# One trunk layer: four gated sequence mixers, output projection and gated feed-forward

A Trainium2 kernel in Tile, and a series of changes to it. Each change is traced through the code, then its result is given.

`trunk` normalises 256 tokens, projects them in four rounds of weight blocks, runs four mixers (`mixer_da`, `mixer_ml`, `mixer_gl`, `mixer_s5`), gates and merges them, and then applies an output projection and a feed-forward part. Each fp32 weight block that `weights` takes is loaded into a `raw` slot and split by ScalarE and VectorE into a rounded `whi` and a remainder `wlo`; TensorE sums three products per block in PSUM banks. The mixers are generators that `gates` advances a few steps after each gate unit, so their instructions interleave with the weight stream. The `ada` columns are row sums; those of `v` = 2, 3 and 4 are drawn by `take_ada` from the list `todo` at chosen points. Tagged pools with fixed slot counts hold all tiles, and dependences recorded in code order, together with slot releases, order the engines.

## The kernel

This version passes the check below. Parts that the changes do not touch are left out, as marked.

~~~python
import math
from contextlib import ExitStack
import numpy as np
import concourse.bass as bass
import concourse.tile as tile
from concourse import mybir
from concourse._compat import with_exitstack
F32 = mybir.dt.float32
F32R = mybir.dt.float32r
I32 = mybir.dt.int32
AF = mybir.ActivationFunctionType
ALU = mybir.AluOpType
AX = mybir.AxisListType
PSUM = bass.MemoryType.PSUM
DRAM = bass.MemoryType.DRAM
P = 128
SEQ = 256
D = 2048
NK = D // P
HID = 5632
NJ = HID // P
EPS = 1e-6
LAM_INIT = 0.8 - 0.6 * math.exp(-0.3 * 0)
ROUNDS = (4, 4, 4, 4)
CH = 1024
NB = 4
NR = 3
NF4 = 15
NA = 4
HP = 300
SER = 3
AW = (0,1)*6
NPRE = 1
AR = (0.5, 0.5, 0.5, 0.5)
AB = 1
NATIVE = ()
S5R = (0.67, 0.67, 0.67, 0.67)
NLEAD = 4
GROUPS = ("gl_r", "gl_v", "da_q", "da_k", "da_v", "s5_u", "ml_q", "ml_k", "ml_v", "ml_o", "gl_qk")
TOKEN_MAJOR = ("da_v", "ml_v", "ml_o", "gl_v", "gl_r")
NEG = -1.0e30
MAGIC = 12582912.0
TWO_PI = 2.0 * math.pi
PI_LO = 3.1415925
VP = {}
# ... lines 46 to 50 left out
VPW = _o
@with_exitstack
def trunk(ctx: ExitStack, tc: tile.TileContext, A: dict, out: bass.AP, dbg=None):
    nc = tc.nc
    ve, se, te, sy = nc.vector, nc.scalar, nc.tensor, nc.sync
    def tt(o, a, b, op):
        return ve.tensor_tensor(out=o, in0=a, in1=b, op=op)
    def ts(o, a, s1, s2, op0, op1=None):
        if op1 is None:
            return ve.tensor_scalar(out=o, in0=a, scalar1=s1, scalar2=None, op0=op0)
        return ve.tensor_scalar(out=o, in0=a, scalar1=s1, scalar2=s2, op0=op0, op1=op1)
    def stt(o, a, s, b, op0, op1, accum=None):
        return ve.scalar_tensor_tensor(out=o, in0=a, scalar=s, in1=b, op0=op0, op1=op1, accum_out=accum)
    def act(o, i, f, bias=None, scale=None, accum=None):
        kw = {}
        if bias is not None:
            kw["bias"] = bias
        if scale is not None:
            kw["scale"] = scale
        if accum is not None:
            kw["accum_out"] = accum
        return se.activation(out=o, in_=i, func=f, **kw)
    def mm(o, l, r, start, stop):
        return te.matmul(o, lhsT=l, rhs=r, start=start, stop=stop, skip_group_check=True)
    def tap(name, ap):
        if dbg is not None and name in dbg:
            sy.dma_start(dbg[name], ap)
    MUL, ADD, SUB, MAX, MIN = ALU.mult, ALU.add, ALU.subtract, ALU.max, ALU.min
    cp = ctx.enter_context(tc.tile_pool(name="cp", bufs=1))
    ring = ctx.enter_context(tc.tile_pool(name="ring", bufs=1))
    hxp = ctx.enter_context(tc.tile_pool(name="hxp", bufs=NK))
    pmm = ctx.enter_context(tc.tile_pool(name="pmm", bufs=4, space=PSUM))
    pmx = ctx.enter_context(tc.tile_pool(name="pmx", bufs=2, space=PSUM))
    ps5 = ctx.enter_context(tc.tile_pool(name="ps5", bufs=1, space=PSUM))
    def mmtile():
        return pmm.tile([P, 512], F32, name="mmt", tag="mmt")
    def mxtile():
        return pmx.tile([P, 512], F32, name="mxt", tag="mxt")
    early = [None]
    def load(src, ada=False):
        if ada and early[0] is not None:
            raw = early[0].tile([P, 2048], F32, name="raw0", tag="raw0", bufs=NA)
        else:
            raw = ring.tile([P, 2048], F32, name="raw", tag="raw", bufs=NR)
        w = src.shape[-1]
        sy.dma_start(raw[:, :w], src)
        return raw[:, :w]
    def split(raw, pool=None, nb=NB):
        pool = pool or ring
        parts = []
        for h in range(0, raw.shape[-1], CH):
            s = raw[:, h : min(h + CH, raw.shape[-1])]
            n = s.shape[-1]
            hi = pool.tile([P, CH], F32R, name="whi", tag="whi", bufs=nb)
            lo = pool.tile([P, CH], F32R, name="wlo", tag="wlo", bufs=nb)
            se.copy(hi[:, :n], s)
            tt(lo[:, :n], s, hi[:, :n].bitcast(F32), SUB)
            parts.append((hi, lo))
        def get(off, width):
            hi, lo = parts[off // CH]
            o = off % CH
            return hi[:, o : o + width], lo[:, o : o + width]
        return get
    def weights(src, pool=None, nb=NB):
        return split(load(src), pool, nb)
    cb = cp.tile([P, D], F32, name="cb")
    vp = cp.tile([P, VPW], F32, name="vp")
    ones = cp.tile([P, P], F32, name="ones")
    ve.memset(ones, 1.0)
    epst = cp.tile([P, 1], F32, name="epst")
    ve.memset(epst, EPS)
    def V(name):
        a, b = VP[name]
        return vp[:, a:b]
    mixers = ExitStack()
    f4 = mixers.enter_context(tc.tile_pool(name="f4", bufs=NF4))
    first = ExitStack()
    fp = first.enter_context(tc.tile_pool(name="fp", bufs=1))
    early[0] = fp
    def f4t(name):
        return f4.tile([P, 4, 256], F32, name=name, tag="f4")
    for q in range(2):
        t = f4t("crow").rearrange("p a b -> p (a b)")
        sy.dma_start(t[0:1, :], A["c_row"][:, q * 1024 : q * 1024 + 1024])
        for b in range(2):
            ps = mmtile()
            mm(ps, ones[0:1, :], t[0:1, b * 512 : b * 512 + 512], True, True)
            c = q * 1024 + b * 512
            act(cb[:, c : c + 512], ps, AF.Silu)
    ada = cp.tile([P, 96], F32, name="ada")
    def ada_tile(v, j):
        raw = load(A["ada"][v, j], ada=True)
        col = ada[:, v * 16 + j : v * 16 + j + 1]
        stt(raw, raw, 1.0, cb, MUL, MUL, accum=col)
        if v > 1 and j == 15:
            tt(ada[:, v * 16 : v * 16 + 16], ada[:, v * 16 : v * 16 + 16], vp[:, v * 16 : v * 16 + 16], ADD)
    todo = [(v, j) for v in (2, 3, 4) for j in range(NK)]
    def take_ada(n):
        for _ in range(n):
            if todo:
                ada_tile(*todo.pop(0))
    for j in range(NPRE):
        ada_tile(0, j)
        ada_tile(1, j)
    sy.dma_start(vp, A["vp"])
    xq = []
    for q in range(4):
        t = f4t(f"xT{q}")
        sy.dma_start(t, A["xT"][:, 4 * q : 4 * q + 4, :])
        xq.append(t)
    pss = mxtile()
    for q in range(4):
        sq = f4t("sq")
        act(sq, xq[q], AF.Square)
        for k in range(4):
            mm(pss[:, :256], ones, sq[:, k, :], q == 0 and k == 0, q == 3 and k == 3)
    rb = fp.tile([P, 256], F32, name="rb")
    act(rb, pss[:, :256], AF.Sqrt, bias=epst, scale=1.0 / D)
    ve.reciprocal(out=rb, in_=rb)
    amul = cp.tile([P, 32], F32, name="amul")
    hx = []
    def chunks():
        for j in range(NK):
# ... lines 174 to 179 left out
            t = hxp.tile([P, 512], F32R, name="hx", tag="hx")
# ... lines 181 to 189 left out
    def mm3(o, whl, xhl, start, stop):
        wh, wl = whl
        mm(o, wh, xhl[:, 0:256], start, False)
        mm(o, wh, xhl[:, 256:512], False, False)
        mm(o, wl, xhl[:, 0:256], False, stop)
    def mm3t(o, whl, xhl, tok, start, stop):
        wh, wl = whl
        xh = xhl[:, tok * P : tok * P + P]
        xl = xhl[:, 256 + tok * P : 256 + tok * P + P]
        mm(o, xh, wh, start, False)
        mm(o, xh, wl, False, False)
        mm(o, xl, wh, False, stop)
    proj = {}
    held = {"gl_r": [mxtile(), mxtile()],
            "gl_v": [ps5.tile([P, 512], F32, name="hs0", tag="ys"), ps5.tile([P, 512], F32, name="hs1", tag="bu")]}
    small = cp.tile([P, 256], F32, name="small")
    def group_mm(gname, banks, get, ks, f, l):
        for b in range(2):
            if gname in TOKEN_MAJOR:
                for i, (o, k) in enumerate(ks):
                    mm3t(banks[b], get(o * 512, 512), hx[k], b, f and i == 0, l and i == len(ks) - 1)
            else:
                for n in range(2):
                    for i, (o, k) in enumerate(ks):
                        mm3(banks[b][:, n * 256 : n * 256 + 256], get(o * 512 + (2 * b + n) * P, P),
                            hx[k], f and n == 0 and i == 0, l and i == len(ks) - 1)
    def group_out(gname, banks, first):
        if first:
            proj[gname] = f4t(gname)
        flat = proj[gname].rearrange("p a b -> p (a b)")
        for b in range(2):
            dst = flat[:, b * 512 : b * 512 + 512]
            if first:
                se.copy(dst, banks[b])
            else:
                tt(dst, banks[b], dst, ADD)
    def need(j):
        while len(hx) <= j:
            next(chunk_steps)
    k0 = 0
    for r, kr in enumerate(ROUNDS):
# ... lines 231 to 233 left out
        if r == 0:
            lead, rest = GROUPS[:NLEAD], GROUPS[NLEAD:]
            lb = {g: held[g] if g in held else [mmtile(), mmtile()] for g in lead}
            for ka in range(0, kr, 2):
                kb = min(ka + 2, kr)
                need(kb - 1)
                for g, gname in enumerate(lead):
                    get = weights(A["w_in0"][g][:, ka * 512 : kb * 512])
                    group_mm(gname, lb[gname], get, [(k - ka, k) for k in range(ka, kb)], ka == 0, kb == kr)
            for gname in lead:
                if gname not in held:
                    group_out(gname, lb[gname], True)
        need(k0 + kr - 1)
        for i, gname in enumerate(rest):
            g = GROUPS.index(gname)
            gets = [weights(A[f"w_in{r}"][g][:, c : min(c + 2048, kr * 512)]) for c in range(0, kr * 512, 2048)]
            def get(off, width):
                return gets[off // 2048](off % 2048, width)
            keep = gname in held
            banks = held[gname] if keep else [mmtile(), mmtile()]
            group_mm(gname, banks, get, [(k, k0 + k) for k in range(kr)], r == 0 or not keep, True)
            if not keep or last:
                group_out(gname, banks, r == 0 or keep)
            if last:
                take_ada(AW[i])
            for _ in range(ahead * (i + 1) // len(rest) - ahead * i // len(rest)):
                next(chunk_steps)
        get = weights(A[f"w_sm{r}"])
        bank = mmtile()
        for k in range(kr):
            mm3(bank[:, :256], get(k * P, P), hx[k0 + k], k == 0, k == kr - 1)
        if r == 0:
            se.copy(small, bank[:, :256])
        else:
            tt(small, bank[:, :256], small, ADD)
        k0 += kr
    for n in GROUPS:
        tap(n, proj[n])
    tap("small", small)
    tap("ada", ada)
    first.close()
    early[0] = None
    mt = mixers.enter_context(tc.tile_pool(name="mt", bufs=2, reuse_waits="tile"))
    def A1(shape, name):
        return mt.tile(shape, F32, name=name, tag="A1", bufs=6)
    def A2(shape, name):
        return mt.tile(shape, F32, name=name, tag="A2", bufs=5)
    ident = cp.tile([P, P], F32, name="ident")
    sy.dma_start(ident, A["ident"])
    tri = mt.tile([P, P], F32, name="tri", tag="tri", bufs=1)
    sy.dma_start(tri, A["tri"])
    biasT = f4t("biasT")
    nlam = mt.tile([P, 1], F32, name="nlam", tag="nlam", bufs=1)
    dpool = mixers.enter_context(tc.tile_pool(name="dpool", bufs=1, space=DRAM))
    otag = {}
    def otile(i, h):
        t = mt.tile([P, 256], F32, name=f"o{i}{h}", tag="o", bufs=8)
        otag[i, h] = t
        return t
    def put_o(i, src):
        for h in range(4):
            ps = mxtile()
            for tb in range(2):
                te.transpose(ps[:, tb * P : tb * P + P], src[:, tb, h * P : h * P + P], ident)
            se.copy(otile(i, h), ps[:, 0:256])
            yield
    def rms_scale(ss, n, c):
        act(ss, ss, AF.Sqrt, bias=epst[: ss.shape[0]], scale=1.0 / n)
        ve.reciprocal(out=ss, in_=ss)
        if c != 1.0:
            ts(ss, ss, c, None, MUL)
    def mixer_da():
        oh = A2([33, 384], "oh")
        sy.dma_start(oh, A["onehot"])
        rl = mt.tile([33, 4], F32, name="rl", tag="rl", bufs=1)
        sy.dma_start(rl, A["relb"])
# ... lines 310 to 317 left out
        sd = dpool.tile([4, 384], F32, name="sd")
# ... lines 319 to 331 left out
        d2 = mt.tile([P, 2], F32, name="d2", tag="d2", bufs=1)
# ... lines 333 to 341 left out
        ss = mt.tile([P, 8], F32, name="ssa", tag="ssa", bufs=1)
        for h in range(4):
            L = [A2([P, 384], "lg") for _ in range(2)]
            st = mt.tile([P, 12], F32, name="st", tag="st")
# ... lines 346 to 361 left out
            for tb in range(2):
                J = P * (tb + 1)
# ... lines 364 to 387 left out
    def log_sigmoid(z, e):
        act(e, z, AF.Abs)
        act(e, e, AF.Exp, scale=-1.0)
        act(e, e, AF.Ln, bias=1.0)
        stt(z, z, 0.0, e, MIN, SUB)
    def mixer_ml():
# ... lines 394 to 432 left out
        col = mt.tile([P, 16], F32, name="mcol", tag="mcol", bufs=1)
# ... lines 434 to 439 left out
        for hp in range(2):
# ... lines 441 to 443 left out
            M = A2([P, 4, P], "mM")
            tt(M, pb.rearrange("p (a b) -> p a b", b=P), trib, ADD)
            E = []
# ... lines 447 to 454 left out
            for n in range(2):
# ... lines 456 to 470 left out
                dn = mt.tile([P, 2], F32, name="mdn", tag="mdn")
# ... lines 472 to 479 left out
    def mixer_gl():
# ... lines 481 to 486 left out
        for n in range(2):
            mm(ps[:, n * 256 : n * 256 + 256], wa[:, n * P : n * P + P], small, n == 0, True)
        z = A2([P, 512], "gz")
        for n in range(2):
            act(z[:, n * 256 : n * 256 + 256], ps[:, n * 256 : n * 256 + 256], AF.Identity,
                bias=V("gla_ba")[:, n : n + 1])
        log_sigmoid(z, A2([P, 512], "gle"))
        yield
        bc = A2([P, 512], "gbc")
        zero = A1([P, 256], "gzero")
        ve.memset(zero, 0.0)
        for n in range(2):
            ve.tensor_tensor_scan(out=bc[:, n * 256 : n * 256 + 256], data0=zero,
                                  data1=z[:, n * 256 : n * 256 + 256], initial=0.0, op0=ADD, op1=ADD)
        qk = proj["gl_qk"].rearrange("p a b -> p (a b)")
        v = proj["gl_v"].rearrange("p a b -> p (a b)").rearrange("p (t f) -> p t f", t=2)
        att = f4t("gatt").rearrange("p a b -> p (a b)").rearrange("p (r h j) -> p r h j", r=2, h=4)
        ve.memset(att, 0.0)
        atx = A2([P, 2, 2, P], "gatx")
        yield
        def products(ks, qs, L):
            w = P if L in (0, P) else P // 2
            for par in range(2):
                ps = mxtile()[:, : 4 * w].rearrange("p (h j) -> p h j", j=w)
                pr = slice(par * 64, par * 64 + 64)
                if L == P:
                    for hh in range(2):
                        mm(ps[:, hh, :], ks[pr, hh * 256 : hh * 256 + P], qs[pr, hh * P : hh * P + P], hh == 0, True)
                    se.copy(atx[:, par], ps[:, 0:2, :])
                    continue
                for c in range(4):
                    mm(ps[:, c, :], ks[pr, c * P : c * P + P], qs[pr, c * w : c * w + w], c == 0, True)
                o, m = att[:, par], masks[:, 6 - int(math.log2(L)) if L else 7, :]
                if L:
                    o = o.rearrange("p h (n l) -> p h n l", l=2 * L)[:, :, :, L:]
                    m = m.rearrange("p (n l) -> p n l", l=2 * L)[:, :, L:]
                    ps = ps.rearrange("p h (n l) -> p h n l", l=L)
                m = m.bitcast(I32).unsqueeze(1)
                ve.copy_predicated(out=o, mask=m.broadcast_to([P, 4] + list(m.shape[2:])), data=ps)
        products(qk[:, 512:1024], qk[:, 0:512], 0)
        yield
        for L in (128, 64, 32, 16, 8, 4, 2, 1):
            E = A2([P, 512], "gE")
            bv, ev, qv, kv = (t.rearrange("p (n l) -> p n l", l=2 * L)
                              for t in (bc, E, qk[:, 0:512], qk[:, 512:1024]))
            tt(ev, bv, bv[:, :, L - 1 : L].broadcast_to([P, 256 // L, 2 * L]), SUB)
            act(ev[:, :, L:], ev[:, :, L:], AF.Exp, scale=1.0 / 16.0)
            act(ev[:, :, :L], ev[:, :, :L], AF.Exp, scale=-1.0 / 16.0)
            qe = A1([P, 256], "gqe")
            tt(qe.rearrange("p (n l) -> p n l", l=L), qv[:, :, L:], ev[:, :, L:], MUL)
            tt(ev[:, :, :L], kv[:, :, :L], ev[:, :, :L], MUL)
            yield
            products(E, qe, L)
            yield
        ob = f4t("ogl").rearrange("p a b -> p (a b)").rearrange("p (t f) -> p t f", t=2)
        rr = proj["gl_r"].rearrange("p a b -> p (a b)").rearrange("p (t f) -> p t f", t=2)
        for tb in range(2):
            ps = mxtile()
            for h in range(4):
                hs = slice(h * P, h * P + P)
                mm(ps[:, hs], att[:, h % 2, (h // 2) * 2 + tb, :], v[:, tb, hs], h == 0, tb == 0)
                if tb == 1:
                    mm(ps[:, hs], atx[:, h % 2, h // 2, :], v[:, 0, hs], False, True)
            ss = mt.tile([P, 4], F32, name="gss", tag="gss")
            for h in range(4):
                junk = A1([P, P], "jk")
                act(junk, ps[:, h * P : h * P + P], AF.Square, scale=0.125, accum=ss[:, h : h + 1])
            rms_scale(ss, P, 0.125)
            for h in range(4):
                hs = slice(h * P, h * P + P)
                stt(ob[:, tb, hs], ps[:, hs], ss[:, h : h + 1], rr[:, tb, hs], MUL, MUL)
            yield
        tap("o_c", ob)
        yield from put_o(2, ob)
    def mixer_s5():
        sp = mt.tile([P, 20, 16], F32, name="sp", tag="sp", bufs=1)
# ... lines 563 to 579 left out
        hp = mt.tile([P, 1], F32, name="hp", tag="hp", bufs=1)
# ... lines 581 to 594 left out
        tt(den, den, t0, ADD)
        ve.reciprocal(out=den, in_=den)
        tt(fr, nr, are, MUL)
        tt(t0, ni, aim, MUL)
# ... lines 599 to 601 left out
        tt(t0, nr, aim, MUL)
        tt(fi, fi, t0, SUB)
        tt(fi, fi, den, MUL)
        yield
        iota = mt.tile([P, 256], F32, name="iota", tag="iota", bufs=1)
        sy.dma_start(iota, A["iota"])
        u = proj["s5_u"]
        z = u
        def sbt(shape, name):
            return mt.tile(shape, F32, name=name, tag="sb", bufs=5)
        for n in range(4):
            bd = sbt([P, 2, 4, 32], "bd")
            sy.dma_start(bd, A["s5_b"][:, :, 4 * n : 4 * n + 4, :])
            cd = sbt([P, 2, 4, 32], "cd")
            sy.dma_start(cd, A["s5_c"][:, :, 4 * n : 4 * n + 4, :])
            ts(cd[:, 1], cd[:, 1], -1.0, None, MUL)
            frb = fr[:, 4 * n : 4 * n + 4].unsqueeze(2).broadcast_to([P, 4, 32])
            fib = fi[:, 4 * n : 4 * n + 4].unsqueeze(2).broadcast_to([P, 4, 32])
            ba = sbt([P, 2, 4, 32], "ba")
            bb = sbt([P, 2, 4, 32], "bb")
            for c in range(2):
                tt(ba[:, c], bd[:, c], frb, MUL)
                tt(bb[:, c], bd[:, 1 - c], fib, MUL)
            tt(ba[:, 0], ba[:, 0], bb[:, 0], SUB)
            tt(ba[:, 1], ba[:, 1], bb[:, 1], ADD)
            bbT = sbt([P, 2, P], "bbT")
            pb = ps5.tile([P, 2, 256], F32, name="bu", tag="bu")
            for c in range(2):
                te.transpose(pb[:, c, 0:P], ba[:, c].rearrange("p t f -> p (t f)"), ident)
            se.copy(bbT, pb[:, :, 0:P])
            yield
            ys = ps5.tile([P, 256], F32, name="ys", tag="ys")
            for ii in range(4):
                i = 4 * n + ii
                rows = slice(ii * 32, ii * 32 + 32)
                cs = mt.tile([P, 2, 256], F32, name="cs", tag="cs")
                fx = mt.tile([P, 256], F32, name="fx", tag="fx", bufs=1)
                ts(fx, iota, ph[:, i : i + 1], MAGIC, MUL, ADD)
                ts(fx, fx, MAGIC, None, SUB)
                stt(fx, iota, ph[:, i : i + 1], fx, MUL, SUB)
                stt(fx, iota, pl[:, i : i + 1], fx, MUL, ADD)
                ts(fx, fx, 0.5, -0.5, MIN, MAX)
                act(cs[:, 1], fx, AF.Sin, scale=2 * PI_LO)
                act(fx, fx, AF.Abs)
                act(cs[:, 0], fx, AF.Sin, bias=hp, scale=-2 * PI_LO)
                if i == 0:
                    tap("cs0", cs)
                bu = ps5.tile([P, 2, 256], F32, name="bu", tag="bu")
                for c in range(2):
                    mm(bu[:, c, :], bbT[rows, c, :], u[rows, n, :], c == 0, True)
                Cb = cs[:, 0:1, :].broadcast_to([P, 2, 256])
                Sb = cs[:, 1:2, :].broadcast_to([P, 2, 256])
                pc = mt.tile([P, 2, 256], F32, name="pc", tag="s5w", bufs=4)
                pq = mt.tile([P, 2, 256], F32, name="pq", tag="s5w", bufs=4)
# ... lines 656 to 659 left out
                zz = mt.tile([P, 2, 256], F32, name="zz", tag="s5w", bufs=4)
# ... lines 661 to 665 left out
                xc = mt.tile([P, 2, 256], F32, name="xc", tag="s5w", bufs=4)
                xs = mt.tile([P, 2, 256], F32, name="xs", tag="s5w", bufs=4)
# ... lines 668 to 673 left out
                yield
            stt(z[:, n, :], u[:, n, :], V("s5_d")[:, n : n + 1], ys, MUL, ADD)
            tap(f"y{n}", z[:, n, :])
            act(z[:, n, :], z[:, n, :], AF.Gelu_apprx_tanh)
            yield
        gw = load(A["glu_w"])
        for n in range(4):
            pg = mxtile()
            for k in range(4):
                mm(pg[:, :256], gw[:, k * 512 + n * P : k * 512 + n * P + P], z[:, k, :], k == 0, k == 3)
            sg = mt.tile([P, 256], F32, name="sg", tag="fx", bufs=1)
            act(sg, pg[:, :256], AF.Sigmoid, bias=V("glu_b")[:, n : n + 1])
            tt(otile(3, n), sg, z[:, n, :], MUL)
            yield
    done = [0]
    adacc = [0]
    sig = {}
    def gate_unit(i, n):
        if n % 4 == 0:
            sig[i, n // 4] = f4t(f"sig{i}{n // 4}")
        get = weights(A["w_gate"][i, n])
        if n % 2 == 0:
            gate_unit.bank = mmtile()
        bank = gate_unit.bank[:, (n % 2) * 256 : (n % 2) * 256 + 256]
        for k in range(NK):
            mm3(bank, get(k * P, P), hx[k], k == 0 and n % 2 == 0, k == NK - 1)
        act(sig[i, n // 4][:, n % 4, :], bank, AF.Identity, bias=V("b_gate")[:, i * 16 + n : i * 16 + n + 1])
        if n == NK - 1:
            for q in range(4):
                act(sig[i, q], sig[i, q], AF.Sigmoid)
    merged = []
    osplit = {}
    def branch_unit(i, ng):
        native = i in NATIVE
        if native:
            raw = load(A["w_branch"][i, ng])
        else:
            if ng == 0:
                for k in range(4):
                    tag, n = ("s5w", 4) if i == 3 else ("A2", 5)
                    t = mt.tile([P, 512], F32R, name="os", tag=tag, bufs=n)
                    se.copy(t[:, 0:256], otag[i, k])
                    tt(t[:, 256:512], otag[i, k], t[:, 0:256].bitcast(F32), SUB)
                    osplit[i, k] = t
            get = weights(A["w_branch"][i, ng])
        take_ada(AB)
        for b in range(2):
            bank = mmtile()
            for n in range(2):
                for k in range(4):
                    c = k * 512 + (2 * b + n) * P
                    o = bank[:, n * 256 : n * 256 + 256]
                    f = n == 0 and k == 0
                    if native:
                        mm(o, raw[:, c : c + P], otag[i, k], f, k == 3)
                    else:
                        mm3(o, get(c, P), osplit[i, k], f, k == 3)
            s = sig[i, ng].rearrange("p a b -> p (a b)")[:, b * 512 : b * 512 + 512]
            tt(s, bank, s, MUL)
            if i > 0:
                m = sig[0, ng].rearrange("p a b -> p (a b)")[:, b * 512 : b * 512 + 512]
                tt(m, m, s, ADD)
            if i == 3:
                for n in range(2):
                    t = hxp.tile([P, 512], F32R, name="mx", tag="hx")
                    merged.append(t)
                    mv = m[:, n * 256 : n * 256 + 256]
                    se.copy(t[:, 0:256], mv)
                    tt(t[:, 256:512], mv, t[:, 0:256].bitcast(F32), SUB)
    def chain(*gs):
        for g in gs:
            yield from g
    serial, s5 = chain(mixer_da(), mixer_ml(), mixer_gl()), mixer_s5()
    def drive(g, steps):
        for _ in range(steps):
            if next(g, "end") == "end":
                return
    def until(g, i):
        while (i, 3) not in otag:
            next(g)
    def gates(i):
        for n in range(NK):
            gate_unit(i, n)
            drive(serial, SER)
            done[0] += S5R[i]
            while done[0] >= 1:
                done[0] -= 1
                drive(s5, 1)
            adacc[0] += AR[i]
            while adacc[0] >= 1:
                adacc[0] -= 1
                take_ada(1)
    gates(0)
    gates(1)
    until(serial, 1)
    for i in range(2):
        for ng in range(4):
            branch_unit(i, ng)
    gates(2)
    until(serial, 2)
    for ng in range(4):
        branch_unit(2, ng)
    gates(3)
    until(s5, 3)
    for ng in range(4):
        branch_unit(3, ng)
    for i in range(4):
        tap(f"mg{i}", sig[0, i])
    mixers.close()
    late = ctx.enter_context(tc.tile_pool(name="late", bufs=1, reuse_waits="tile"))
    x1 = []
    for tok in range(2):
        x1.append(late.tile([P, D], F32, name=f"x1_{tok}"))
    rowd = ctx.enter_context(tc.tile_pool(name="rowd", bufs=2, space=DRAM))
    def gate_row(v, gidx):
        g = cp.tile([P, 16], F32, name=f"gcol{v}")
        tt(g, ada[:, v * 16 : v * 16 + 16], V("norm_g")[:, gidx * 16 : gidx * 16 + 16], MUL)
        ps = mxtile()
        te.transpose(ps[:16, :P], g, ident)
        gt = cp.tile([16, P], F32, name=f"grow{v}", tag="grow")
        se.copy(gt, ps[:16, :P])
        row = rowd.tile([16, P], F32, name=f"rowd{v}", tag="rowd")
        sy.dma_start(row, gt)
        return row.rearrange("a b -> (a b)").unsqueeze(0)
    hid_stack = ExitStack()
    mid = hid_stack.enter_context(tc.tile_pool(name="mid", bufs=1, reuse_waits="tile"))
    gm = mid.tile([P, D], F32, name="gm")
    sy.dma_start(gm, gate_row(2, 1).broadcast_to([P, D]))
    mixt = [mid.tile([P, D], F32, name=f"mixt{tok}") for tok in range(2)]
    def sqsum(src, dst):
        j = mid.tile([P, 512], F32, name="sqj", tag="sqj", bufs=1)
        act(j, src, AF.Square, accum=dst)
    def token_major(src, xhl, nkq, cg, out_fn, ahead=1, pool=None, nb=NB):
        banks = [mmtile(), mmtile()]
        kq = 0
        while kq < nkq:
            n = ahead if kq == nkq - ahead else 1
            take_ada(1)
            gets = [weights(src[cg, kq + i], pool, nb) for i in range(n)]
            for tok in range(2):
                for i in range(n):
                    for k in range(4):
                        mm3t(banks[tok], gets[i](k * 512, 512), xhl[4 * (kq + i) + k], tok,
                             kq + i == 0 and k == 0, kq + i == nkq - 1 and k == 3)
                if kq + n == nkq:
                    out_fn(tok, banks[tok])
            kq += n
    st1 = [mid.tile([P, 12], F32, name=f"st1_{tok}") for tok in range(2)]
    h2 = []
    def residual(tok):
        st = st1[tok]
        ve.tensor_reduce(out=st[:, 4:5], in_=st[:, 0:4], axis=AX.X, op=ADD)
        rms_scale(st[:, 4:5], D, 1.0)
        for q in range(4):
            cs_ = slice(q * 512, q * 512 + 512)
            stt(x1[tok][:, cs_], mixt[tok][:, cs_], st[:, 4:5], x1[tok][:, cs_], MUL, ADD)
            act(mixt[tok][:, cs_], x1[tok][:, cs_], AF.Square, accum=st[:, 5 + q : 6 + q])
        ve.tensor_reduce(out=st[:, 9:10], in_=st[:, 5:9], axis=AX.X, op=ADD)
        rms_scale(st[:, 9:10], D, 1.0)
        tap(f"x1_{tok}", x1[tok])
    def second_norm(tok):
        st = st1[tok]
        for q in range(4):
            cs_ = slice(q * 512, q * 512 + 512)
            ts(mixt[tok][:, cs_], x1[tok][:, cs_], st[:, 9:10], None, MUL)
            ps = mxtile()
            for i in range(4):
                te.transpose(ps[:, i * P : i * P + P], mixt[tok][:, (4 * q + i) * P : (4 * q + i) * P + P], ident)
            for i in range(4):
                j = 4 * q + i
                if tok == 0:
                    h2.append(hxp.tile([P, 512], F32R, name=f"h2_{j}", tag="hx"))
                hf = mid.tile([P, P], F32, name="hf2", tag="hf2", bufs=2)
                ts(hf, ps[:, i * P : i * P + P], amul[:, 16 + j : 17 + j], ada[:, 48 + j : 49 + j], MUL, ADD)
                hi = h2[j][:, tok * P : tok * P + P]
                se.copy(hi, hf)
                tt(h2[j][:, 256 + tok * P : 256 + tok * P + P], hf, hi.bitcast(F32), SUB)
    def mix_out(cg):
        cs_ = slice(cg * 512, cg * 512 + 512)
        def f(tok, bank):
            if cg < 3:
                sqsum(bank, st1[tok][:, cg : cg + 1])
                tt(mixt[tok][:, cs_], bank, gm[:, cs_], MUL)
                return
            with tc.high_priority(offset=HP * tok):
                sqsum(bank, st1[tok][:, cg : cg + 1])
                tt(mixt[tok][:, cs_], bank, gm[:, cs_], MUL)
                residual(tok)
            second_norm(tok)
        return f
    for cg in range(4):
        if cg in (1, 2):
            sy.dma_start(x1[cg - 1], A["x_tok"][cg - 1])
        if cg < 3:
            token_major(A["w_out"], merged, 4, cg, mix_out(cg))
        else:
            take_ada(len(todo))
            stt(amul[:, 16:32], ada[:, 64:80], 1.0, vp[:, 96 + 32 : 96 + 48], ADD, MUL)
            token_major(A["w_out"], merged, 4, cg, mix_out(cg), 4, mid, 8)
        if cg == 0:
            act(st1[0][:, 11:12], st1[0][:, 0:1], AF.Sqrt)
    hid_stack.close()
    hp_ = ctx.enter_context(tc.tile_pool(name="hp", bufs=1, reuse_waits="tile"))
    hid = []
    for j in range(NJ):
        bank = mmtile()
        gets = [weights(A["ffn_in"][j, s]) for s in range(2)]
        order = [(k, s) for s in range(2) for k in range(NK)] if j else [(k, s) for k in range(NK) for s in range(2)]
        for k, s in order:
            mm3(bank[:, s * 256 : s * 256 + 256], gets[s](k * P, P), h2[k], s == 0 and k == 0, k == NK - 1)
        sa = hp_.tile([P, 256], F32, name="sa", tag="sa", bufs=2)
        act(sa, bank[:, 0:256], AF.Silu)
        tt(sa, bank[:, 256:512], sa, MUL)
        t = hp_.tile([P, 512], F32R, name=f"hid{j}")
        se.copy(t[:, 0:256], sa)
        tt(t[:, 256:512], sa, t[:, 0:256].bitcast(F32), SUB)
        hid.append(t)
        if j % 2 == 0 and j // 2 < NK:
            ada_tile(5, j // 2)
    grow = gate_row(5, 3)
    gf = []
    for q in range(4):
        t = hxp.tile([P, 512], F32, name="gf", tag="hx")
        sy.dma_start(t, grow[:, q * 512 : q * 512 + 512].broadcast_to([P, 512]))
        gf.append(t)
    st2 = [cp.tile([P, 6], F32, name=f"st2_{tok}") for tok in range(2)]
    yt = {}
    def ffn_out(cg):
        def f(tok, bank):
            jt = hxp.tile([P, 512], F32, name="jt", tag="hx")
            act(jt, bank, AF.Square, accum=st2[tok][:, cg : cg + 1])
            y = hxp.tile([P, 512], F32, name="yt", tag="hx")
            tt(y, bank, gf[cg], MUL)
            yt[tok, cg] = y
        return f
# ... lines 909 to 920 left out
def layout(i):
# ... lines 922 to 929 left out
    def fm(v, n):
        return np.asarray(v, f).reshape(n, P).T
    def st(v):
        return np.asarray(v, f).reshape(16, P).T
    vp = np.zeros((P, VPW), f)
    def put(name, arr):
        s, e = VP[name]
        vp[: arr.shape[0], s:e] = arr
# ... lines 938 to 978 left out
    def bd(v, chan_first):
        v = np.asarray(v, f)[0]
        v = v.transpose(0, 2, 1) if chan_first else v
        o = np.zeros((P, 16, 32), f)
        for t in range(16):
            for g in range(2):
                o[g * 64 : g * 64 + 64, t, g * 16 : g * 16 + 16] = v[2 * t + g]
        return o
# ... lines 987 to 1011 left out
def kernel(**inputs):
# ... lines 1013 to 1017 left out
    for name, arr in host.items():
        arrays[f"in_{name}"] = arr
        aps[name] = nc.dram_tensor(f"in_{name}", arr.shape, F32, kind="ExternalInput").ap()
    out = nc.dram_tensor("out_x", (2, P, D), F32, kind="ExternalOutput").ap()
# ... lines 1022 to 1026 left out
~~~

## The check

Each version is built for the chip and then run in the instruction-level simulator with its race detector on. The run must end, and the outputs must be finite and agree with the reference within bounds. A version can fail by a data race (a PSUM bank conflict among them), a semaphore race, a deadlock, NaN or inf, wrong values, a read of memory that it has not written, or a refusal by the build. The simulator fills memory that was never written with NaN and refuses most reads of bytes that still belong to an earlier tile. Tile gives a tile its slot at its first write; tiles of one tag take their slots in the order in which the code first writes them, while other ready work may be reordered; a deadlock over slots is found when the kernel is built.

## Change 1, to the kernel above

This one passes the check and is taken as given; a later change starts from it.

~~~diff
--- before.py
+++ after.py
@@ -28,8 +28,17 @@
 NF4 = 15
 NA = 4
 HP = 300
+WP = 0
+NX = 1
+BA1 = 4
+BA2 = 4
+BO = 8
+BSB = 4
+BCS = 1
+ACH = 1024
+VCH = 1024
 SER = 3
-AW = (0,1)*6
+AW = (0, 1) * 6
 NPRE = 1
 AR = (0.5, 0.5, 0.5, 0.5)
 AB = 1
@@ -95,16 +104,24 @@
         w = src.shape[-1]
         sy.dma_start(raw[:, :w], src)
         return raw[:, :w]
+    wide, turn = [None], [0]
     def split(raw, pool=None, nb=NB):
-        pool = pool or ring
         parts = []
         for h in range(0, raw.shape[-1], CH):
             s = raw[:, h : min(h + CH, raw.shape[-1])]
             n = s.shape[-1]
-            hi = pool.tile([P, CH], F32R, name="whi", tag="whi", bufs=nb)
-            lo = pool.tile([P, CH], F32R, name="wlo", tag="wlo", bufs=nb)
-            se.copy(hi[:, :n], s)
-            tt(lo[:, :n], s, hi[:, :n].bitcast(F32), SUB)
+            turn[0] += 1
+            more = pool is None and wide[0] is not None and turn[0] % (NB + NX) >= NB
+            p, bufs = (wide[0], NX) if more else (pool or ring, nb)
+            hi = p.tile([P, CH], F32R, name="whi", tag="whi", bufs=bufs)
+            lo = p.tile([P, CH], F32R, name="wlo", tag="wlo", bufs=bufs)
+            with tc.high_priority(offset=WP):
+                for c in range(0, n, ACH):
+                    e = min(c + ACH, n)
+                    se.copy(hi[:, c:e], s[:, c:e])
+                for c in range(0, n, VCH):
+                    e = min(c + VCH, n)
+                    tt(lo[:, c:e], s[:, c:e], hi[:, c:e].bitcast(F32), SUB)
             parts.append((hi, lo))
         def get(off, width):
             hi, lo = parts[off // CH]
@@ -124,6 +141,8 @@
         return vp[:, a:b]
     mixers = ExitStack()
     f4 = mixers.enter_context(tc.tile_pool(name="f4", bufs=NF4))
+    if NX:
+        wide[0] = mixers.enter_context(tc.tile_pool(name="wide", bufs=NX))
     first = ExitStack()
     fp = first.enter_context(tc.tile_pool(name="fp", bufs=1))
     early[0] = fp
@@ -275,9 +294,9 @@
     early[0] = None
     mt = mixers.enter_context(tc.tile_pool(name="mt", bufs=2, reuse_waits="tile"))
     def A1(shape, name):
-        return mt.tile(shape, F32, name=name, tag="A1", bufs=6)
+        return mt.tile(shape, F32, name=name, tag="A1", bufs=BA1)
     def A2(shape, name):
-        return mt.tile(shape, F32, name=name, tag="A2", bufs=5)
+        return mt.tile(shape, F32, name=name, tag="A2", bufs=BA2)
     ident = cp.tile([P, P], F32, name="ident")
     sy.dma_start(ident, A["ident"])
     tri = mt.tile([P, P], F32, name="tri", tag="tri", bufs=1)
@@ -287,7 +306,7 @@
     dpool = mixers.enter_context(tc.tile_pool(name="dpool", bufs=1, space=DRAM))
     otag = {}
     def otile(i, h):
-        t = mt.tile([P, 256], F32, name=f"o{i}{h}", tag="o", bufs=8)
+        t = mt.tile([P, 256], F32, name=f"o{i}{h}", tag="o", bufs=BO)
         otag[i, h] = t
         return t
     def put_o(i, src):
@@ -608,7 +627,7 @@
         u = proj["s5_u"]
         z = u
         def sbt(shape, name):
-            return mt.tile(shape, F32, name=name, tag="sb", bufs=5)
+            return mt.tile(shape, F32, name=name, tag="sb", bufs=BSB)
         for n in range(4):
             bd = sbt([P, 2, 4, 32], "bd")
             sy.dma_start(bd, A["s5_b"][:, :, 4 * n : 4 * n + 4, :])
@@ -634,7 +653,7 @@
             for ii in range(4):
                 i = 4 * n + ii
                 rows = slice(ii * 32, ii * 32 + 32)
-                cs = mt.tile([P, 2, 256], F32, name="cs", tag="cs")
+                cs = mt.tile([P, 2, 256], F32, name="cs", tag="cs", bufs=BCS)
                 fx = mt.tile([P, 256], F32, name="fx", tag="fx", bufs=1)
                 ts(fx, iota, ph[:, i : i + 1], MAGIC, MUL, ADD)
                 ts(fx, fx, MAGIC, None, SUB)
@@ -710,7 +729,7 @@
         else:
             if ng == 0:
                 for k in range(4):
-                    tag, n = ("s5w", 4) if i == 3 else ("A2", 5)
+                    tag, n = ("s5w", 4) if i == 3 else ("A2", BA2)
                     t = mt.tile([P, 512], F32R, name="os", tag=tag, bufs=n)
                     se.copy(t[:, 0:256], otag[i, k])
                     tt(t[:, 256:512], otag[i, k], t[:, 0:256].bitcast(F32), SUB)
@@ -779,6 +798,7 @@
         branch_unit(3, ng)
     for i in range(4):
         tap(f"mg{i}", sig[0, i])
+    wide[0] = None
     mixers.close()
     late = ctx.enter_context(tc.tile_pool(name="late", bufs=1, reuse_waits="tile"))
     x1 = []
@@ -869,7 +889,7 @@
         else:
             take_ada(len(todo))
             stt(amul[:, 16:32], ada[:, 64:80], 1.0, vp[:, 96 + 32 : 96 + 48], ADD, MUL)
-            token_major(A["w_out"], merged, 4, cg, mix_out(cg), 4, mid, 8)
+            token_major(A["w_out"], merged, 4, cg, mix_out(cg), 4, mid, 8192 // CH)
         if cg == 0:
             act(st1[0][:, 11:12], st1[0][:, 0:1], AF.Sqrt)
     hid_stack.close()
~~~

## Change 2, on top of change 1

~~~diff
--- before.py
+++ after.py
@@ -104,17 +104,14 @@
         w = src.shape[-1]
         sy.dma_start(raw[:, :w], src)
         return raw[:, :w]
-    wide, turn = [None], [0]
     def split(raw, pool=None, nb=NB):
+        pool = pool or ring
         parts = []
         for h in range(0, raw.shape[-1], CH):
             s = raw[:, h : min(h + CH, raw.shape[-1])]
             n = s.shape[-1]
-            turn[0] += 1
-            more = pool is None and wide[0] is not None and turn[0] % (NB + NX) >= NB
-            p, bufs = (wide[0], NX) if more else (pool or ring, nb)
-            hi = p.tile([P, CH], F32R, name="whi", tag="whi", bufs=bufs)
-            lo = p.tile([P, CH], F32R, name="wlo", tag="wlo", bufs=bufs)
+            hi = pool.tile([P, CH], F32R, name="whi", tag="whi", bufs=nb)
+            lo = pool.tile([P, CH], F32R, name="wlo", tag="wlo", bufs=nb)
             with tc.high_priority(offset=WP):
                 for c in range(0, n, ACH):
                     e = min(c + ACH, n)
@@ -141,8 +138,6 @@
         return vp[:, a:b]
     mixers = ExitStack()
     f4 = mixers.enter_context(tc.tile_pool(name="f4", bufs=NF4))
-    if NX:
-        wide[0] = mixers.enter_context(tc.tile_pool(name="wide", bufs=NX))
     first = ExitStack()
     fp = first.enter_context(tc.tile_pool(name="fp", bufs=1))
     early[0] = fp
@@ -798,7 +793,6 @@
         branch_unit(3, ng)
     for i in range(4):
         tap(f"mg{i}", sig[0, i])
-    wide[0] = None
     mixers.close()
     late = ctx.enter_context(tc.tile_pool(name="late", bufs=1, reuse_waits="tile"))
     x1 = []
~~~

The change removes the `wide` pool and its `turn` counter, so `split` takes every `whi` and `wlo` tile from the passed pool or `ring`. Two things are to be checked: whether the `NB` slots of `ring` cover all pairs that one set of `weights` results keeps live, and whether no remaining statement depends on `wide` or `turn`.

`CH` is 1024 and `NB` is 4, so a 2048-column load makes two pairs. In round 0 a lead load covers `kb - ka` = 2 blocks of 512 columns, one pair. For the rest, `range(0, kr * 512, 2048)` with `kr` = 4 has one entry, two pairs. `w_sm` is read as four blocks of 128 columns, one pair. `gate_unit` and `branch_unit` read 2048 columns each, two pairs. The `ffn_in` loop holds two `gets` of 2048 columns, four pairs, which equals `NB`.

The call with `ahead` = 4 passes `mid` and `8192 // CH` = 8 slots for its 4 x 2 pairs. Code after `mixers.close()` already took `(pool or ring, nb)`, because `wide[0] = None` made `more` false there. Apart from the subtraction that writes `wlo`, a pair's readers are matmuls of its own set, so no reader waits for a pair of a later set and the slots return.

`pool = pool or ring` now binds the name that both `pool.tile` calls use, with `bufs=nb`. The definition, the test in `more`, the pool under `if NX:` and the reset leave together. `NX` stays as an assigned constant, which changes nothing.

Verdict: it passes the check.

Result: the version passed the check.

## Change 3, to the kernel above

~~~diff
--- before.py
+++ after.py
@@ -29,12 +29,11 @@
 NA = 4
 HP = 300
 SER = 3
-AW = (0,1)*6
 NPRE = 1
-AR = (0.5, 0.5, 0.5, 0.5)
+AR = (.5,.25,.25,.5)
 AB = 1
 NATIVE = ()
-S5R = (0.67, 0.67, 0.67, 0.67)
+S5R = (.67,.67,.67,.67)
 NLEAD = 4
 GROUPS = ("gl_r", "gl_v", "da_q", "da_k", "da_v", "s5_u", "ml_q", "ml_k", "ml_v", "ml_o", "gl_qk")
 TOKEN_MAJOR = ("da_v", "ml_v", "ml_o", "gl_v", "gl_r")
@@ -144,11 +143,6 @@
         stt(raw, raw, 1.0, cb, MUL, MUL, accum=col)
         if v > 1 and j == 15:
             tt(ada[:, v * 16 : v * 16 + 16], ada[:, v * 16 : v * 16 + 16], vp[:, v * 16 : v * 16 + 16], ADD)
-    todo = [(v, j) for v in (2, 3, 4) for j in range(NK)]
-    def take_ada(n):
-        for _ in range(n):
-            if todo:
-                ada_tile(*todo.pop(0))
     for j in range(NPRE):
         ada_tile(0, j)
         ada_tile(1, j)
@@ -254,8 +248,6 @@
             group_mm(gname, banks, get, [(k, k0 + k) for k in range(kr)], r == 0 or not keep, True)
             if not keep or last:
                 group_out(gname, banks, r == 0 or keep)
-            if last:
-                take_ada(AW[i])
             for _ in range(ahead * (i + 1) // len(rest) - ahead * i // len(rest)):
                 next(chunk_steps)
         get = weights(A[f"w_sm{r}"])
@@ -504,39 +496,38 @@
         ve.memset(att, 0.0)
         atx = A2([P, 2, 2, P], "gatx")
         yield
-        def products(ks, qs, L):
-            w = P if L in (0, P) else P // 2
+        def products(qs, ks, lvl):
             for par in range(2):
-                ps = mxtile()[:, : 4 * w].rearrange("p (h j) -> p h j", j=w)
+                ps = mxtile().rearrange("p (h j) -> p h j", h=4)
                 pr = slice(par * 64, par * 64 + 64)
-                if L == P:
+                if lvl == "x":
                     for hh in range(2):
-                        mm(ps[:, hh, :], ks[pr, hh * 256 : hh * 256 + P], qs[pr, hh * P : hh * P + P], hh == 0, True)
+                        o = hh * 256
+                        mm(ps[:, hh, :], ks[pr, o : o + P], qs[pr, o + P : o + 256], hh == 0, True)
                     se.copy(atx[:, par], ps[:, 0:2, :])
-                    continue
-                for c in range(4):
-                    mm(ps[:, c, :], ks[pr, c * P : c * P + P], qs[pr, c * w : c * w + w], c == 0, True)
-                o, m = att[:, par], masks[:, 6 - int(math.log2(L)) if L else 7, :]
-                if L:
-                    o = o.rearrange("p h (n l) -> p h n l", l=2 * L)[:, :, :, L:]
-                    m = m.rearrange("p (n l) -> p n l", l=2 * L)[:, :, L:]
-                    ps = ps.rearrange("p h (n l) -> p h n l", l=L)
-                m = m.bitcast(I32).unsqueeze(1)
-                ve.copy_predicated(out=o, mask=m.broadcast_to([P, 4] + list(m.shape[2:])), data=ps)
-        products(qk[:, 512:1024], qk[:, 0:512], 0)
+                else:
+                    for c in range(4):
+                        o = c * P
+                        mm(ps[:, c, :], ks[pr, o : o + P], qs[pr, o : o + P], c == 0, True)
+                    ve.copy_predicated(
+                        out=att[:, par],
+                        mask=masks[:, lvl : lvl + 1, :].bitcast(I32).broadcast_to([P, 4, P]), data=ps)
+        products(qk[:, 0:512], qk[:, 512:1024], 7)
         yield
-        for L in (128, 64, 32, 16, 8, 4, 2, 1):
+        for li, L in enumerate((128, 64, 32, 16, 8, 4, 2, 1)):
+            nb = 512 // (2 * L)
             E = A2([P, 512], "gE")
-            bv, ev, qv, kv = (t.rearrange("p (n l) -> p n l", l=2 * L)
-                              for t in (bc, E, qk[:, 0:512], qk[:, 512:1024]))
-            tt(ev, bv, bv[:, :, L - 1 : L].broadcast_to([P, 256 // L, 2 * L]), SUB)
-            act(ev[:, :, L:], ev[:, :, L:], AF.Exp, scale=1.0 / 16.0)
-            act(ev[:, :, :L], ev[:, :, :L], AF.Exp, scale=-1.0 / 16.0)
-            qe = A1([P, 256], "gqe")
-            tt(qe.rearrange("p (n l) -> p n l", l=L), qv[:, :, L:], ev[:, :, L:], MUL)
-            tt(ev[:, :, :L], kv[:, :, :L], ev[:, :, :L], MUL)
-            yield
-            products(E, qe, L)
+            bv = bc.rearrange("p (n l) -> p n l", l=2 * L)
+            tt(E.rearrange("p (n l) -> p n l", l=2 * L), bv,
+               bv[:, :, L - 1 : L].broadcast_to([P, nb, 2 * L]), SUB)
+            act(E, E, AF.Abs)
+            act(E, E, AF.Exp, scale=-1.0 / 16.0)
+            qe = A2([P, 512], "gqe")
+            ke = A2([P, 512], "gke")
+            tt(qe, qk[:, 0:512], E, MUL)
+            tt(ke, qk[:, 512:1024], E, MUL)
+            yield
+            products(qe, ke, "x" if L == 128 else li - 1)
             yield
         ob = f4t("ogl").rearrange("p a b -> p (a b)").rearrange("p (t f) -> p t f", t=2)
         rr = proj["gl_r"].rearrange("p a b -> p (a b)").rearrange("p (t f) -> p t f", t=2)
@@ -687,6 +678,11 @@
             yield
     done = [0]
     adacc = [0]
+    todo = [(v, j) for v in (2, 3, 4) for j in range(NK)]
+    def take_ada(n):
+        for _ in range(n):
+            if todo:
+                ada_tile(*todo.pop(0))
     sig = {}
     def gate_unit(i, n):
         if n % 4 == 0:
@@ -783,7 +779,9 @@
     late = ctx.enter_context(tc.tile_pool(name="late", bufs=1, reuse_waits="tile"))
     x1 = []
     for tok in range(2):
-        x1.append(late.tile([P, D], F32, name=f"x1_{tok}"))
+        t = late.tile([P, D], F32, name=f"x1_{tok}")
+        sy.dma_start(t, A["x_tok"][tok])
+        x1.append(t)
     rowd = ctx.enter_context(tc.tile_pool(name="rowd", bufs=2, space=DRAM))
     def gate_row(v, gidx):
         g = cp.tile([P, 16], F32, name=f"gcol{v}")
@@ -862,16 +860,14 @@
             second_norm(tok)
         return f
     for cg in range(4):
-        if cg in (1, 2):
-            sy.dma_start(x1[cg - 1], A["x_tok"][cg - 1])
+        take_ada(len(todo) - (12, 8, 4, 0)[cg])
         if cg < 3:
             token_major(A["w_out"], merged, 4, cg, mix_out(cg))
         else:
-            take_ada(len(todo))
-            stt(amul[:, 16:32], ada[:, 64:80], 1.0, vp[:, 96 + 32 : 96 + 48], ADD, MUL)
             token_major(A["w_out"], merged, 4, cg, mix_out(cg), 4, mid, 8)
         if cg == 0:
             act(st1[0][:, 11:12], st1[0][:, 0:1], AF.Sqrt)
+            stt(amul[:, 16:32], ada[:, 64:80], 1.0, vp[:, 96 + 32 : 96 + 48], ADD, MUL)
     hid_stack.close()
     hp_ = ctx.enter_context(tc.tile_pool(name="hp", bufs=1, reuse_waits="tile"))
     hid = []
~~~

The change rewrites the gl mixer's level loop with full-width `gqe` and `gke` tiles, alters `AR`, moves the `take_ada` calls, loads `x1` earlier and computes `amul[:, 16:32]` after the first `token_major`. Two things are to be checked: whether five `A2` slots cover `gbc`, `gatx`, `gE`, `gqe` and `gke`, and whether all of `ada[:, 64:80]` is written before that `stt` reads it.

`A2` has `bufs=5`. `gz` and `gle` have no reader after the `tensor_tensor_scan` calls. `gbc` is read at every level, and `gatx` is first written in the `"x"` products of the first level, when `gE`, `gqe` and `gke` exist: 1 + 3 + 1 = 5. `gE` is last read by the two `MUL` lines and `gqe`, `gke` by their own level's matmuls, so the next level waits only for finished work. Five slots cover the loop.

`todo` holds 48 entries, `v` = 2, 3, 4 in that order. `gates` takes 16 times `AR`: 8 + 4 + 4 + 8 = 24. The sixteen `branch_unit` calls take one each, giving 40. At `cg` = 0 `take_ada(len(todo) - 12)` is `take_ada(-4)`, an empty range. `token_major` then takes four, giving 44.

The 44 are all of `v` = 2 and 3 and `j` = 0 to 11 of `v` = 4, columns 64 to 75. The `stt` after that group reads `ada[:, 64:80]`. Columns 76 to 79 have no earlier writer, so it reads memory never written.

Verdict: it reads memory that it has not written, or goes out of bounds.

Result: the version read memory that it had not written, or went out of bounds.

~~~text
RuntimeError: Attempt to read data for sbuf tensor ada_101 (id: 12) accessed memory that's partially uninitialized
~~~

## Change 4, to the kernel above

This one passes the check and is taken as given; a later change starts from it.

~~~diff
--- before.py
+++ after.py
@@ -29,7 +29,6 @@
 NA = 4
 HP = 300
 SER = 3
-AW = (0,1)*6
 NPRE = 1
 AR = (0.5, 0.5, 0.5, 0.5)
 AB = 1
@@ -144,11 +143,6 @@
         stt(raw, raw, 1.0, cb, MUL, MUL, accum=col)
         if v > 1 and j == 15:
             tt(ada[:, v * 16 : v * 16 + 16], ada[:, v * 16 : v * 16 + 16], vp[:, v * 16 : v * 16 + 16], ADD)
-    todo = [(v, j) for v in (2, 3, 4) for j in range(NK)]
-    def take_ada(n):
-        for _ in range(n):
-            if todo:
-                ada_tile(*todo.pop(0))
     for j in range(NPRE):
         ada_tile(0, j)
         ada_tile(1, j)
@@ -254,8 +248,6 @@
             group_mm(gname, banks, get, [(k, k0 + k) for k in range(kr)], r == 0 or not keep, True)
             if not keep or last:
                 group_out(gname, banks, r == 0 or keep)
-            if last:
-                take_ada(AW[i])
             for _ in range(ahead * (i + 1) // len(rest) - ahead * i // len(rest)):
                 next(chunk_steps)
         get = weights(A[f"w_sm{r}"])
@@ -504,39 +496,38 @@
         ve.memset(att, 0.0)
         atx = A2([P, 2, 2, P], "gatx")
         yield
-        def products(ks, qs, L):
-            w = P if L in (0, P) else P // 2
+        def products(qs, ks, lvl):
             for par in range(2):
-                ps = mxtile()[:, : 4 * w].rearrange("p (h j) -> p h j", j=w)
+                ps = mxtile().rearrange("p (h j) -> p h j", h=4)
                 pr = slice(par * 64, par * 64 + 64)
-                if L == P:
+                if lvl == "x":
                     for hh in range(2):
-                        mm(ps[:, hh, :], ks[pr, hh * 256 : hh * 256 + P], qs[pr, hh * P : hh * P + P], hh == 0, True)
+                        o = hh * 256
+                        mm(ps[:, hh, :], ks[pr, o : o + P], qs[pr, o + P : o + 256], hh == 0, True)
                     se.copy(atx[:, par], ps[:, 0:2, :])
-                    continue
-                for c in range(4):
-                    mm(ps[:, c, :], ks[pr, c * P : c * P + P], qs[pr, c * w : c * w + w], c == 0, True)
-                o, m = att[:, par], masks[:, 6 - int(math.log2(L)) if L else 7, :]
-                if L:
-                    o = o.rearrange("p h (n l) -> p h n l", l=2 * L)[:, :, :, L:]
-                    m = m.rearrange("p (n l) -> p n l", l=2 * L)[:, :, L:]
-                    ps = ps.rearrange("p h (n l) -> p h n l", l=L)
-                m = m.bitcast(I32).unsqueeze(1)
-                ve.copy_predicated(out=o, mask=m.broadcast_to([P, 4] + list(m.shape[2:])), data=ps)
-        products(qk[:, 512:1024], qk[:, 0:512], 0)
+                else:
+                    for c in range(4):
+                        o = c * P
+                        mm(ps[:, c, :], ks[pr, o : o + P], qs[pr, o : o + P], c == 0, True)
+                    ve.copy_predicated(
+                        out=att[:, par],
+                        mask=masks[:, lvl : lvl + 1, :].bitcast(I32).broadcast_to([P, 4, P]), data=ps)
+        products(qk[:, 0:512], qk[:, 512:1024], 7)
         yield
-        for L in (128, 64, 32, 16, 8, 4, 2, 1):
+        for li, L in enumerate((128, 64, 32, 16, 8, 4, 2, 1)):
+            nb = 512 // (2 * L)
             E = A2([P, 512], "gE")
-            bv, ev, qv, kv = (t.rearrange("p (n l) -> p n l", l=2 * L)
-                              for t in (bc, E, qk[:, 0:512], qk[:, 512:1024]))
-            tt(ev, bv, bv[:, :, L - 1 : L].broadcast_to([P, 256 // L, 2 * L]), SUB)
-            act(ev[:, :, L:], ev[:, :, L:], AF.Exp, scale=1.0 / 16.0)
-            act(ev[:, :, :L], ev[:, :, :L], AF.Exp, scale=-1.0 / 16.0)
-            qe = A1([P, 256], "gqe")
-            tt(qe.rearrange("p (n l) -> p n l", l=L), qv[:, :, L:], ev[:, :, L:], MUL)
-            tt(ev[:, :, :L], kv[:, :, :L], ev[:, :, :L], MUL)
-            yield
-            products(E, qe, L)
+            bv = bc.rearrange("p (n l) -> p n l", l=2 * L)
+            tt(E.rearrange("p (n l) -> p n l", l=2 * L), bv,
+               bv[:, :, L - 1 : L].broadcast_to([P, nb, 2 * L]), SUB)
+            act(E, E, AF.Abs)
+            act(E, E, AF.Exp, scale=-1.0 / 16.0)
+            qe = A2([P, 512], "gqe")
+            ke = A2([P, 512], "gke")
+            tt(qe, qk[:, 0:512], E, MUL)
+            tt(ke, qk[:, 512:1024], E, MUL)
+            yield
+            products(qe, ke, "x" if L == 128 else li - 1)
             yield
         ob = f4t("ogl").rearrange("p a b -> p (a b)").rearrange("p (t f) -> p t f", t=2)
         rr = proj["gl_r"].rearrange("p a b -> p (a b)").rearrange("p (t f) -> p t f", t=2)
@@ -687,6 +678,11 @@
             yield
     done = [0]
     adacc = [0]
+    todo = [(v, j) for v in (2, 3, 4) for j in range(NK)]
+    def take_ada(n):
+        for _ in range(n):
+            if todo:
+                ada_tile(*todo.pop(0))
     sig = {}
     def gate_unit(i, n):
         if n % 4 == 0:
@@ -754,7 +750,7 @@
     def gates(i):
         for n in range(NK):
             gate_unit(i, n)
-            drive(serial, SER)
+            drive(serial, 3)
             done[0] += S5R[i]
             while done[0] >= 1:
                 done[0] -= 1
@@ -783,7 +779,9 @@
     late = ctx.enter_context(tc.tile_pool(name="late", bufs=1, reuse_waits="tile"))
     x1 = []
     for tok in range(2):
-        x1.append(late.tile([P, D], F32, name=f"x1_{tok}"))
+        t = late.tile([P, D], F32, name=f"x1_{tok}")
+        sy.dma_start(t, A["x_tok"][tok])
+        x1.append(t)
     rowd = ctx.enter_context(tc.tile_pool(name="rowd", bufs=2, space=DRAM))
     def gate_row(v, gidx):
         g = cp.tile([P, 16], F32, name=f"gcol{v}")
@@ -862,16 +860,14 @@
             second_norm(tok)
         return f
     for cg in range(4):
-        if cg in (1, 2):
-            sy.dma_start(x1[cg - 1], A["x_tok"][cg - 1])
+        take_ada(len(todo) - (12, 8, 4, 0)[cg])
         if cg < 3:
             token_major(A["w_out"], merged, 4, cg, mix_out(cg))
         else:
-            take_ada(len(todo))
-            stt(amul[:, 16:32], ada[:, 64:80], 1.0, vp[:, 96 + 32 : 96 + 48], ADD, MUL)
             token_major(A["w_out"], merged, 4, cg, mix_out(cg), 4, mid, 8)
         if cg == 0:
             act(st1[0][:, 11:12], st1[0][:, 0:1], AF.Sqrt)
+            stt(amul[:, 16:32], ada[:, 64:80], 1.0, vp[:, 96 + 32 : 96 + 48], ADD, MUL)
     hid_stack.close()
     hp_ = ctx.enter_context(tc.tile_pool(name="hp", bufs=1, reuse_waits="tile"))
     hid = []
~~~

## Change 5, on top of change 4

~~~diff
--- before.py
+++ after.py
@@ -30,10 +30,10 @@
 HP = 300
 SER = 3
 NPRE = 1
-AR = (0.5, 0.5, 0.5, 0.5)
+AR = (.5,.25,.25,.5)
 AB = 1
 NATIVE = ()
-S5R = (0.67, 0.67, 0.67, 0.67)
+S5R = (.67,.67,.67,.67)
 NLEAD = 4
 GROUPS = ("gl_r", "gl_v", "da_q", "da_k", "da_v", "s5_u", "ml_q", "ml_k", "ml_v", "ml_o", "gl_qk")
 TOKEN_MAJOR = ("da_v", "ml_v", "ml_o", "gl_v", "gl_r")
@@ -806,7 +806,6 @@
         kq = 0
         while kq < nkq:
             n = ahead if kq == nkq - ahead else 1
-            take_ada(1)
             gets = [weights(src[cg, kq + i], pool, nb) for i in range(n)]
             for tok in range(2):
                 for i in range(n):
@@ -818,7 +817,7 @@
             kq += n
     st1 = [mid.tile([P, 12], F32, name=f"st1_{tok}") for tok in range(2)]
     h2 = []
-    def residual(tok):
+    def second_norm(tok):
         st = st1[tok]
         ve.tensor_reduce(out=st[:, 4:5], in_=st[:, 0:4], axis=AX.X, op=ADD)
         rms_scale(st[:, 4:5], D, 1.0)
@@ -829,8 +828,6 @@
         ve.tensor_reduce(out=st[:, 9:10], in_=st[:, 5:9], axis=AX.X, op=ADD)
         rms_scale(st[:, 9:10], D, 1.0)
         tap(f"x1_{tok}", x1[tok])
-    def second_norm(tok):
-        st = st1[tok]
         for q in range(4):
             cs_ = slice(q * 512, q * 512 + 512)
             ts(mixt[tok][:, cs_], x1[tok][:, cs_], st[:, 9:10], None, MUL)
@@ -849,18 +846,13 @@
     def mix_out(cg):
         cs_ = slice(cg * 512, cg * 512 + 512)
         def f(tok, bank):
-            if cg < 3:
-                sqsum(bank, st1[tok][:, cg : cg + 1])
-                tt(mixt[tok][:, cs_], bank, gm[:, cs_], MUL)
-                return
-            with tc.high_priority(offset=HP * tok):
-                sqsum(bank, st1[tok][:, cg : cg + 1])
-                tt(mixt[tok][:, cs_], bank, gm[:, cs_], MUL)
-                residual(tok)
-            second_norm(tok)
+            sqsum(bank, st1[tok][:, cg : cg + 1])
+            tt(mixt[tok][:, cs_], bank, gm[:, cs_], MUL)
+            if cg == 3:
+                second_norm(tok)
         return f
     for cg in range(4):
-        take_ada(len(todo) - (12, 8, 4, 0)[cg])
+        take_ada(len(todo))
         if cg < 3:
             token_major(A["w_out"], merged, 4, cg, mix_out(cg))
         else:
~~~

The change lowers two `AR` entries, drains `todo` before each output group instead of inside `token_major`, and merges `residual` into `second_norm` without the priority block. Two things are to be checked: whether the `h2` tiles can get `hx` slots given that token block 1 still reads `merged`, and whether every column of `ada[:, 64:80]` is written before `amul[:, 16:32]` is computed.

`merged` fills all `NK` = 16 slots of tag `hx`, and `second_norm(0)` is traced before token block 1's matmuls of the last group, which still read those tiles. For `cg` = 3 `ahead` is 4, so all four `gets` are split into eight pairs of `mid` slots before either block. Block 1's 48 matmuls need only those pairs, `merged` and `banks[1]`, one of the four `pmm` slots.

The transposes of block 0 can fill the two `pmx` banks and stall there, since `hi` needs an `hx` slot. Block 1's matmuls need neither `pmx` nor `h2`, so they are ready work and proceed. They are the last readers of `merged`; its sixteen slots come free and the `h2` writes follow. No circle forms.

`gates` takes 8 + 4 + 4 + 8 = 24 entries of `todo` and the branch units 16, leaving 8 of 48. `take_ada(len(todo))` at `cg` = 0 takes those eight, `(4, 8)` to `(4, 15)`, and the last one adds the `vp` columns. The `stt` comes after that group in the code, so columns 64 to 79 are all written.

Verdict: it passes the check.

Result: the version passed the check.

## Change 6, on top of change 5

~~~diff
--- before.py
+++ after.py
@@ -27,13 +27,11 @@
 NR = 3
 NF4 = 15
 NA = 4
-HP = 300
-SER = 3
 NPRE = 1
-AR = (.5,.25,.25,.5)
+AR = (0.5, 0.5, 0.5, 0.5)
 AB = 1
 NATIVE = ()
-S5R = (.67,.67,.67,.67)
+S5R = (0.67, 0.67, 0.67, 0.67)
 NLEAD = 4
 GROUPS = ("gl_r", "gl_v", "da_q", "da_k", "da_v", "s5_u", "ml_q", "ml_k", "ml_v", "ml_o", "gl_qk")
 TOKEN_MAJOR = ("da_v", "ml_v", "ml_o", "gl_v", "gl_r")
@@ -856,10 +854,11 @@
         if cg < 3:
             token_major(A["w_out"], merged, 4, cg, mix_out(cg))
         else:
+            take_ada(len(todo))
+            stt(amul[:, 16:32], ada[:, 64:80], 1.0, vp[:, 96 + 32 : 96 + 48], ADD, MUL)
             token_major(A["w_out"], merged, 4, cg, mix_out(cg), 4, mid, 8)
         if cg == 0:
             act(st1[0][:, 11:12], st1[0][:, 0:1], AF.Sqrt)
-            stt(amul[:, 16:32], ada[:, 64:80], 1.0, vp[:, 96 + 32 : 96 + 48], ADD, MUL)
     hid_stack.close()
     hp_ = ctx.enter_context(tc.tile_pool(name="hp", bufs=1, reuse_waits="tile"))
     hid = []
~~~

The change deletes `HP` and `SER`, sets every `AR` entry to 0.5 and moves the `amul[:, 16:32]` computation from after the first output group to just before the last. Two things are to be checked: whether no remaining code reads `HP` or `SER`, and whether `amul[:, 16:32]` is written from a complete `ada[:, 64:80]` before `second_norm` reads it.

`HP` had its printed use in `with tc.high_priority(offset=HP * tok):`, and `SER` in `drive(serial, SER)`. In the version this change starts from, `mix_out` has no priority block: `f` calls `sqsum`, then `tt`, then `second_norm(tok)` if `cg == 3`. `gates` there reads `drive(serial, 3)`. No printed line of that version reads `HP` or `SER`, so deleting them leaves no name there unbound.

With `AR` at 0.5, four `gates` calls take 4 x 8 = 32 entries of `todo`, and sixteen `branch_unit` calls take 16. That is all 48, so `ada[:, 64:80]` and its `vp` addition at `j` = 15 are written before the output loop. Both `take_ada(len(todo))` calls find an empty list.

The `stt` into `amul[:, 16:32]` now stands in the `else` branch, before `token_major(A["w_out"], merged, 4, cg, mix_out(cg), 4, mid, 8)`. `second_norm` reads `amul[:, 16 + j : 17 + j]`, and `f` calls it only when `cg` is 3, inside that call. The write precedes the read in code order, and the recorded dependence keeps it so on the engines.

Verdict: it passes the check.

Result: the version passed the check.

## Change 7, on top of change 5

~~~diff
--- before.py
+++ after.py
@@ -27,13 +27,11 @@
 NR = 3
 NF4 = 15
 NA = 4
-HP = 300
-SER = 3
 NPRE = 1
-AR = (.5,.25,.25,.5)
+AR = (0.5, 0.5, 0.5, 0.5)
 AB = 1
 NATIVE = ()
-S5R = (.67,.67,.67,.67)
+S5R = (0.67, 0.67, 0.67, 0.67)
 NLEAD = 4
 GROUPS = ("gl_r", "gl_v", "da_q", "da_k", "da_v", "s5_u", "ml_q", "ml_k", "ml_v", "ml_o", "gl_qk")
 TOKEN_MAJOR = ("da_v", "ml_v", "ml_o", "gl_v", "gl_r")
@@ -806,6 +804,7 @@
         kq = 0
         while kq < nkq:
             n = ahead if kq == nkq - ahead else 1
+            take_ada(1)
             gets = [weights(src[cg, kq + i], pool, nb) for i in range(n)]
             for tok in range(2):
                 for i in range(n):
@@ -828,6 +827,8 @@
         ve.tensor_reduce(out=st[:, 9:10], in_=st[:, 5:9], axis=AX.X, op=ADD)
         rms_scale(st[:, 9:10], D, 1.0)
         tap(f"x1_{tok}", x1[tok])
+    def second_norm(tok):
+        st = st1[tok]
         for q in range(4):
             cs_ = slice(q * 512, q * 512 + 512)
             ts(mixt[tok][:, cs_], x1[tok][:, cs_], st[:, 9:10], None, MUL)
~~~

The change deletes `HP` and `SER`, sets `AR` to 0.5 throughout, restores `take_ada(1)` in `token_major` and inserts a `def second_norm(tok)` line midway through the existing function. Two things are to be checked: whether `ada[:, 64:80]` is complete before `amul[:, 16:32]` is computed, and whether the statements that update `x1[tok]` and write `st[:, 9:10]` run before the normalisation reads them.

`AR` at 0.5 makes the four `gates` calls take 32 entries of `todo`, and the sixteen `branch_unit` calls take the other 16. The list of 48 is empty before the output loop, so `take_ada(1)` in `token_major` does nothing. Columns 64 to 79 of `ada` are complete when the `stt` after the first group reads them, and that place holds.

The inserted `def second_norm(tok):` stands at the same indentation as the first one, so it ends that function and binds its name again. `f` calls `second_norm(tok)` later, when the name means the second body. The first body is never called. In it stand the two `tensor_reduce` lines, both `rms_scale` calls and the `stt` that adds `mixt` into `x1[tok]`.

By the last group `st1[0]` has columns 0 to 3 from `sqsum` and column 11 from the `Sqrt`. The first statement of the loop, `ts(mixt[tok][:, cs_], x1[tok][:, cs_], st[:, 9:10], None, MUL)`, reads column 9, which has no writer; its bytes in `mid` are leftovers of earlier use. The missing residual in `x1` is a second fault, met only in later values.

Verdict: it reads memory that it has not written, or goes out of bounds.

Result: the version read memory that it had not written, or went out of bounds.

~~~text
RuntimeError: Attempt to read data for sbuf tensor st1_0_9137 (id: 1084) accessed memory that's potentially conflicting with
  - sig20_6210 (line 128, id: 746)
~~~

## Change 8, on top of change 2

~~~diff
--- before.py
+++ after.py
@@ -29,12 +29,11 @@
 NA = 4
 HP = 300
 WP = 0
-NX = 1
-BA1 = 4
-BA2 = 4
+BA1 = 6
+BA2 = 5
 BO = 8
-BSB = 4
-BCS = 1
+BSB = 3
+BCS = 2
 ACH = 1024
 VCH = 1024
 SER = 3
~~~

The change deletes `NX` and resets slot counts: `BA1` to 6, `BA2` to 5, `BSB` to 3 and `BCS` to 2. Two things are to be checked: whether the `mt` pool with the larger `A1`, `A2` and `cs` counts still fits in SBUF, and whether the `sb` slots cover `bd`, `cd`, `ba`, `bb` and `bbT` at every first write in `mixer_s5`.

`A1`, `A2` and `cs` return to the 6, 5 and 2 slots of the kernel at the top, and with the `wide` pool gone the pools beside `mt` are the same as there. `sb` has three slots against five, each 2 x 4 x 32 x 4 = 1024 bytes, so `mt` is 2 KiB smaller than in that kernel. The pool fits.

In `mixer_s5` the first writes of tag `sb` come in the order `bd`, `cd`, `ba`, `bb`, `bbT`. The two DMAs and `tt(ba[:, c], bd[:, c], frb, MUL)` take slots one, two and three. `tt(bb[:, c], bd[:, 1 - c], fib, MUL)` then needs a fourth.

None of the three can leave. `bd` is an input of that very write. `ba` is still to be combined by `tt(ba[:, 0], ba[:, 0], bb[:, 0], SUB)`, which needs `bb`. `cd`, the `s5_c` block, is left for the readout into `ys` in the `ii` loop; that readout starts from `bu`, made from `bbT`, made from the combined `ba`, which again needs `bb`. Three slots are held and the fourth tile is awaited by all holders: the circle is closed and the build stops.

Verdict: it deadlocks.

Result: the version deadlocked.

~~~text
DeadlockException: Deadlock detected!
Tile bb_3206 (needed by I-3208, InstTensorTensor from kernel.py::65) is waiting for a slot of tag 'sb' of pool 'mt' (bufs=3); all of that tag's slots are held by ba_3205, bd_3200, cd_3202.
Tile fx_4126 (needed by I-4127, InstTensorScalarPtr from kernel.py::69) is waiting for a slot of tag 'fx' (without tag= or offset=, a tile's tag is its name) of pool 'mt' (bufs=1); all of that tag's slots are held by fx_3832.
Tile cs_3831 (needed by I-3838, InstActivation from kernel.py::80) is waiting for a slot of tag 'cs' (without tag= or offset=, a tile's tag is its name) of pool 'mt' (bufs=2); all of that tag's slots are held by cs_3309, cs_3583.
[cut]
~~~
